# A change to a kernel

A Trainium2 kernel in raw Bass for eight cores. Each change is traced through the code before it is run; then its result is given, and at the end why.

## The inputs

From the reference program:

~~~python
D_MODEL = 2048
BATCH = 8
SEQ = 2048
DEPTH = 1
D_MIX = D_MODEL
HEAD_DIM = 64
D_ATTN = D_MIX // 2
N_Q_HEADS = D_ATTN // HEAD_DIM
N_KV_HEADS = 4
Q_PER_KV = N_Q_HEADS // N_KV_HEADS
D_KV = N_KV_HEADS * HEAD_DIM
WINDOW = 128
BLOCK = 128
ROPE_THETA = 10000.0
D_SSM = D_MIX - D_ATTN
SSM_GROUP = 16
N_SSM_GROUPS = D_SSM // SSM_GROUP
SSM_STATE = 64
D_IN = D_ATTN + 2 * D_KV + D_SSM
D_FF = ((8 * D_MODEL // 3 + 255) // 256) * 256
RMS_EPS = 1e-6
kernel_name = 'hymba_swa_sink_s5_sandwich_block'
def setup_inputs(seed: int = 0) -> dict:
    key = jax.random.key(seed)
    ks = jax.random.split(key, 24)
    f32 = jnp.float32
    def nrm(k, shape, scale):
        return jax.random.normal(k, shape, f32) * scale
    def gain(k, width):
        return 1.0 + nrm(k, (DEPTH, width), 0.05)
    G, N, P = N_SSM_GROUPS, SSM_STATE, SSM_GROUP
    x = nrm(ks[0], (BATCH, SEQ, D_MODEL), 1.0)
    positions = jnp.tile(jnp.arange(SEQ, dtype=jnp.int32)[None, :], (BATCH, 1))
    return {
        'x': x,
        'positions': positions,
        'g_pre_mix': gain(ks[1], D_MODEL),
        'w_in': nrm(ks[2], (DEPTH, D_MODEL, D_IN), D_MODEL ** -0.5),
        'sinks': nrm(ks[3], (DEPTH, N_Q_HEADS), 1.0),
        'a_re': -0.5 + nrm(ks[4], (DEPTH, G, N), 0.01),
        'a_im': math.pi * jnp.arange(N, dtype=f32)[None, None, :] + nrm(ks[5], (DEPTH, G, N), 0.01),
        'log_dt': jax.random.uniform(ks[6], (DEPTH, G), f32, math.log(1e-3), math.log(1e-1)),
        'b_re': nrm(ks[7], (DEPTH, G, N, P), (2 * P) ** -0.5),
        'b_im': nrm(ks[8], (DEPTH, G, N, P), (2 * P) ** -0.5),
        'c_re': nrm(ks[9], (DEPTH, G, P, N), (2 * N) ** -0.5),
        'c_im': nrm(ks[10], (DEPTH, G, P, N), (2 * N) ** -0.5),
        'd_skip': nrm(ks[11], (DEPTH, G, P), 1.0),
        'w_glu': nrm(ks[12], (DEPTH, D_SSM, D_SSM), D_SSM ** -0.5),
        'b_glu': nrm(ks[13], (DEPTH, D_SSM), 0.01),
        'g_attn_out': gain(ks[14], D_ATTN),
        'g_ssm_out': gain(ks[15], D_SSM),
        'w_o': nrm(ks[16], (DEPTH, D_MIX, D_MODEL), D_MIX ** -0.5),
        'g_post_mix': gain(ks[17], D_MODEL),
        'g_pre_ffn': gain(ks[18], D_MODEL),
        'w_gate': nrm(ks[19], (DEPTH, D_MODEL, D_FF), D_MODEL ** -0.5),
        'w_up': nrm(ks[20], (DEPTH, D_MODEL, D_FF), D_MODEL ** -0.5),
        'w_down': nrm(ks[21], (DEPTH, D_FF, D_MODEL), D_FF ** -0.5),
        'g_post_ffn': gain(ks[22], D_MODEL),
    }
~~~

## The kernel

This version passes the check below. Parts that the changes do not touch are left out, as marked.

~~~python
import sys
import math
import heapq
import numpy as np
from contextlib import ExitStack
import concourse.bass as bass
import concourse.mybir as mybir
from concourse.bass_utils import run_bass_kernel_spmd
F32 = mybir.dt.float32
BF16 = mybir.dt.bfloat16
I32 = mybir.dt.int32
AF = mybir.ActivationFunctionType
ALU = mybir.AluOpType
AX = mybir.AxisListType
BASE = 17408
GRAN = 32
ESZ = {F32: 4, BF16: 2, I32: 4}
N_SP_SEMS = 44
N_SW_SEMS = 24
TABLE_US = 1.4
SET_OF = {AF.Exp: (6, 0), AF.Ln: (6,), AF.Sin: (18,), AF.Silu: (18,), AF.Gelu_apprx_tanh: (11,), AF.Tanh: (0, 11, 18)}
SET_NAME = {0: "exp_and_others", 6: "natural_log_exp_and_others", 18: "silu_and_others", 11: "gelu_apprx_tanh_and_others"}
# ... lines 23 to 25 left out
    def __init__(self):
        self.deps = {}
        self.rdeps = []
        self.dma = False
        self.sem = None
        self.val = 0
        self.prev = None
        self.signal = False
        self.aset = None
        self.nb = 0
        self.load = None
class Eng:
    def __init__(self, P, name):
        self.P = P
        self.name = name
    def __getattr__(self, method):
        P, name = self.P, self.name
        def call(*args, **kw):
            return P.record(name, method, args, kw)
        return call
def _free(ap):
    n = 1
    for s, c in ap.ap[1:]:
        n *= c
    return n
def ap_bytes(ap):
    n = 1
    for s, c in ap.ap:
        n *= c
    return n * ESZ[ap.dtype]
class Prog:
# ... lines 57 to 63 left out
        self.prio = 0.0
        self.exp0 = False
        self.tag = ""
        self.V = Eng(self, "vector")
        self.A = Eng(self, "scalar")
        self.G = Eng(self, "gpsimd")
        self.T = Eng(self, "tensor")
# ... lines 71 to 112 left out
        op.prio = self.prio
# ... lines 114 to 125 left out
    def group(self):
        P = self
        class G:
            def __enter__(s):
                P.cur = P.begin("tensor")
                return P.cur
            def __exit__(s, *a):
                P.cur = None
        return G()
    def _dep(self, op, d, raw):
        if d is op:
            return
        if d.eng == op.eng and not d.dma:
            if op.eng == "tensor" or (not raw and not op.dma and not STRICT):
                op.deps.setdefault(d.idx, 0)
                return
        op.deps[d.idx] = 1
# ... lines 143 to 211 left out
    def record(self, eng, method, args, kw):
# ... lines 213 to 224 left out
        return op
    def dma(self, out, in_, q="sync", rk=(), wk=(), cast=False, **kw):
        op = self.begin(q)
        op.dma = True
        kw = dict(kw, out=out, in_=in_)
        op.calls.append(("dma_start", (), kw))
        self.track(op, (), kw, "dma")
        self.touch(op, [("d", k) for k in rk], 0xFF, False)
        self.touch(op, [("d", k) for k in wk], 0xFF, True)
        nb = max(ap_bytes(out), ap_bytes(in_))
        tr = kw.get("transpose")
        op.dur = (1.5 if tr else 0.6) if q == "sync" else 1.0
        op.nb = nb / (200.0 if tr else 250.0) / 1000.0
        return op
    def pick(self, st):
        return st[0]
# ... lines 241 to 330 left out
    def emit(self):
# ... lines 332 to 380 left out
        with ExitStack() as st:
            sems = {e: st.enter_context(nc.semaphore("es_" + e)) for e in self.order}
            for pl in pools.values():
                for s in pl:
                    sems[s] = st.enter_context(nc.semaphore("d_%s%d" % s))
# ... lines 386 to 412 left out
PE_SLACK = 0.6
SLACK = 0.2
SWITCH_PRIO = 400.0
STRICT = True
D = 2048
L = 2048
NT = 16
DFF = 5632
NFC = 44
EPS = 1e-6
INV2PI = 1.0 / (2.0 * math.pi)
TWO_PI = 2.0 * math.pi * (1.0 - 2e-7)
MAGIC = 12582912.0
KB = 1024
C_INVF = 0
C_SINK = 32
C_GSSM = 48
C_BGLU = 56
C_ARA = 64
C_AIA = 96
C_LDA = 128
C_KT = 160
C_DSK = 177
NSM = 241
GPRIO = 405.0
APR = 10.0
ADV = 0.0
LOOK = 2
def build_nc():
    nc = bass.Bass("TRN2", target_bir_lowering=False)
    def din(name, shape, dt=F32):
        return nc.dram_tensor(name, list(shape), dt, kind="ExternalInput").ap()
    def dscr(name, shape, dt):
        return nc.dram_tensor(name, list(shape), dt, kind="Internal").ap()
# ... lines 447 to 451 left out
    gvecs = din("gvecs", [5, D])
# ... lines 453 to 460 left out
    out = nc.dram_tensor("out", [L, D], F32, kind="ExternalOutput").ap()
    hscr = dscr("hscr", [L, D], F32)
    ffscr = dscr("ffscr", [1024, D], F32)
# ... lines 464 to 466 left out
    def sb(nm, off, shape, dt):
        cnt[0] += 1
        return nc.alloc_sbuf_tensor_at("%s.%d" % (nm, cnt[0]), list(shape), dt, offset=BASE + off)
    def cap(t, off, dims):
        return bass.AP(tensor=t, offset=off, ap=[list(d) for d in dims])
    P = Prog(nc)
    V, A, G, T = P.V, P.A, P.G, P.T
    with ExitStack() as st:
        ps = st.enter_context(nc.psum_tensor("ps", [128, 8, 512], F32))
        psb = ps[:, :, :].bitcast(BF16)
        XN = 0
        QO = 64 * KB
        KVO = 96 * KB
        WSO = 114 * KB
        SO = 146 * KB
        CO = 198 * KB
# ... lines 483 to 507 left out
        def col(n=1):
            c = scol[0]
            scol[0] = (c + 8) % 64
            return stat[:, c:c + n, 0]
# ... lines 512 to 515 left out
        P.prio = -1000.0
# ... lines 517 to 519 left out
        xs = [sb("xs", SO + 24 * KB + 4 * KB * i, [128, 2048], BF16) for i in range(2)]
        w_in_v = w_in.rearrange("(c p) n -> p c n", p=128)
        def load_w(slot, c0, rk=(), wk=()):
            for i in range(2):
                P.dma(ws[slot][:, 8 * i:8 * i + 8, :], w_in_v[:, 8 * i:8 * i + 8, c0:c0 + 512], q="gpsimd", rk=rk,
                      wk=[(k, i) for k in wk])
# ... lines 526 to 530 left out
        load_w(0, 1536, wk=("wu",))
        V.tensor_copy(out=identb[:, :], in_=idf[:, :])
        V.tensor_scalar(out=negib[:, :], in0=idf[:, :], scalar1=-1.0, scalar2=None, op0=ALU.mult)
# ... lines 534 to 537 left out
        V.tensor_reduce(out=ngs[:, :], in_=sm[:, C_SINK:C_SINK + 16].rearrange("p (a b) -> p a b", a=4), axis=AX.X,
                        op=ALU.max, negate=True)
        V.tensor_scalar(out=hb[:, :], in0=sm[:, C_BGLU:C_BGLU + 8], scalar1=0.5, scalar2=None, op0=ALU.mult)
        def rstd(r, ms, k=0):
            A.activation(out=r, in_=ms, func=AF.Ln, bias=epsb[:, k:k + 1])
            A.activation(out=r, in_=r, func=AF.Exp, scale=-0.5)
        def frac(dst, src, tmp):
            V.tensor_scalar(out=tmp, in0=src, scalar1=MAGIC, scalar2=MAGIC, op0=ALU.add, op1=ALU.subtract)
            V.tensor_tensor(out=dst, in0=src, in1=tmp, op=ALU.subtract)
# ... lines 547 to 566 left out
        P.prio = -500.0
        for tt in range(NT):
            xnorm(tt)
        load_w(1, 2048)
        P.prio = 50.0
# ... lines 572 to 574 left out
        V.tensor_copy(out=posf[:, :], in_=posi[:, :])
        V.tensor_tensor(out=rt0[:, :, :], in0=cap(posf, 0, [[16, 128], [1, 16], [0, 32]]),
                        in1=cap(sm, C_INVF, [[NSM, 128], [0, 16], [1, 32]]), op=ALU.mult)
        V.tensor_scalar(out=rt0[:, :, :], in0=rt0[:, :, :], scalar1=INV2PI, scalar2=None, op0=ALU.mult)
        frac(rt2[:, :, :], rt0[:, :, :], rt1[:, :, :])
        A.activation(out=rt0[:, :, :], in_=rt2[:, :, :], func=AF.Abs)
        A.activation(out=snT[:, :, 1, :], in_=rt2[:, :, :], func=AF.Sin, scale=TWO_PI)
        A.activation(out=snT[:, :, 0, :], in_=rt2[:, :, :], func=AF.Sin, scale=-TWO_PI)
        A.activation(out=cosT[:, :, :], in_=rt0[:, :, :], func=AF.Sin, scale=-TWO_PI, bias=pih[:, :])
        P.prio = -100.0
        PR = QO
# ... lines 586 to 590 left out
        LP = sb("LP", PR + 14336, [128, 2, 544], F32)
        TT_ = [sb("TT", PR + 18688 + 2304 * i, [128, 576], F32) for i in range(4)]
        Kst = sb("Kst", PR + 27904, [128, 8, 128], BF16)
        sv = [sb("sv", PR + 29952 + 128 * i, [128, 32], F32) for i in range(12)]
        RO = SO + 32 * KB
# ... lines 596 to 602 left out
        ARA, AIA, LDA = (sm[:, c:c + 32] for c in (C_ARA, C_AIA, C_LDA))
        dtA, marg, thp, nr, den, f1, f2, fre, fim, den2, f3, f4 = [s[:, :] for s in sv[:12]]
        dt_t, marg_t, thp_t, fre_t, fim_t = sv[0], sv[1], sv[2], sv[7], sv[8]
        A.activation(out=dtA, in_=LDA, func=AF.Exp)
        V.tensor_tensor(out=marg, in0=ARA, in1=dtA, op=ALU.mult)
        V.scalar_tensor_tensor(out=thp, in0=AIA, scalar=INV2PI, in1=dtA, op0=ALU.mult, op1=ALU.mult)
        t0, t1, t2, t3 = [cap(t, 0, [[576, 128], [32, 17], [1, 32]]) for t in TT_]
        kbc = cap(sm, C_KT, [[NSM, 128], [1, 17], [0, 32]])
        V.tensor_tensor(out=t0, in0=cap(marg_t, 0, [[32, 128], [0, 17], [1, 32]]), in1=kbc, op=ALU.mult)
        A.activation(out=t0, in_=t0, func=AF.Exp)
        V.tensor_tensor(out=t1, in0=cap(thp_t, 0, [[32, 128], [0, 17], [1, 32]]), in1=kbc, op=ALU.mult)
        frac(t1, t1, t2)
        V.tensor_copy(out=f8[:, :], in_=TT_[1][:, 512:544])
        V.tensor_copy(out=rho8[:, :], in_=TT_[0][:, 512:544])
        A.activation(out=t2, in_=t1, func=AF.Abs)
        A.activation(out=t3, in_=t1, func=AF.Sin, scale=TWO_PI)
        A.activation(out=t2, in_=t2, func=AF.Sin, scale=-TWO_PI, bias=pih[:, :])
        LPr = LP[:, 0, :].rearrange("p (k q) -> p k q", q=32)
        LPi = LP[:, 1, :].rearrange("p (k q) -> p k q", q=32)
        V.tensor_tensor(out=LPr, in0=t0, in1=t2, op=ALU.mult)
        V.tensor_tensor(out=LPi, in0=t0, in1=t3, op=ALU.mult)
        lre, lim = LP[:, 0, 288:320], LP[:, 1, 288:320]
        V.tensor_scalar(out=nr, in0=lre, scalar1=-1.0, scalar2=None, op0=ALU.add)
        V.tensor_tensor(out=den, in0=ARA, in1=ARA, op=ALU.mult)
        V.tensor_tensor(out=den2, in0=AIA, in1=AIA, op=ALU.mult)
        V.tensor_tensor(out=den, in0=den, in1=den2, op=ALU.add)
        V.reciprocal(out=den, in_=den)
        V.tensor_tensor(out=f1, in0=nr, in1=ARA, op=ALU.mult)
        V.tensor_tensor(out=f2, in0=lim, in1=AIA, op=ALU.mult)
        V.tensor_tensor(out=f1, in0=f1, in1=f2, op=ALU.add)
        V.tensor_tensor(out=fre, in0=f1, in1=den, op=ALU.mult)
        V.tensor_tensor(out=f3, in0=lim, in1=ARA, op=ALU.mult)
        V.tensor_tensor(out=f4, in0=nr, in1=AIA, op=ALU.mult)
        V.tensor_tensor(out=f3, in0=f3, in1=f4, op=ALU.subtract)
        V.tensor_tensor(out=fim, in0=f3, in1=den, op=ALU.mult)
        def v16(ap_):
            return ap_.rearrange("p (q n) -> p q n", n=16)
# ... lines 640 to 643 left out
        V.tensor_tensor(out=u0, in0=Br, in1=frb, op=ALU.mult)
        V.tensor_tensor(out=u1, in0=Bi, in1=fib, op=ALU.mult)
        V.tensor_tensor(out=v16(Bb[:, 0, :]), in0=u0, in1=u1, op=ALU.subtract)
        V.tensor_tensor(out=u0, in0=Bi, in1=frb, op=ALU.mult)
        V.tensor_tensor(out=u1, in0=Br, in1=fib, op=ALU.mult)
        V.tensor_tensor(out=v16(Bb[:, 1, :]), in0=u0, in1=u1, op=ALU.add)
        A.activation(out=Bh[:, :, :], in_=Bb[:, :, :], func=AF.Copy)
        A.activation(out=Cf[:, 1, :], in_=Cf[:, 1, :], func=AF.Copy, scale=-1.0)
        def prep(b):
            q0 = 4 * b
            def lk(ri, k0, nk):
                return cap(LP, 544 * ri + 32 * k0 + q0, [[1088, 128], [1, 4], [32, nk], [0, 16]])
            def bc(t, ri, nk):
                return cap(t, 512 * ri + 16 * q0, [[1024, 128], [16, 4], [0, nk], [1, 16]])
            def o(t, nk):
                return cap(t, 0, [[576, 128], [16 * nk, 4], [16, nk], [1, 16]])
            def oA(ri):
                return cap(A1s[b % 2], 128 * ri, [[1024, 128], [256, 4], [16, 8], [1, 16]])
            def oC(ri):
                return cap(CLs[b % 3], 144 * ri, [[1152, 128], [288, 4], [16, 9], [1, 16]])
# ... lines 664 to 692 left out
        def bank3():
            bk = pj[0] % 3
            pj[0] += 1
            return bk
        def proj_u(h):
            sl = ws[h % 2]
            for tb in range(4):
                for blk in range(4):
                    bk = bank3()
                    with P.group():
                        for c in range(16):
                            T.matmul(ps[:, bk, :], lhsT=sl[:, c, blk * 128:(blk + 1) * 128],
                                     rhs=xnT[:, c, tb * 512:(tb + 1) * 512], start=(c == 0), stop=(c == 15))
                    A.activation(out=ust[:, blk, :, tb * 64:(tb + 1) * 64],
                                 in_=ps[:, bk, :].rearrange("p (c j) -> p j c", j=8), func=AF.Copy)
            for blk in range(4):
                c0 = (4 * h + blk) * 128
                P.dma(uscr[:, c0:c0 + 128, :].rearrange("j p c -> p j c"), ust[:, blk, :, :], wk=[("u", 4 * h + blk)])
        RK = WSO + 16 * KB
        rbuf = []
        for o_ in (RK, RK + 3072):
# ... lines 714 to 718 left out
        nh_ = [0]
        def load_h(segs, rk=()):
            w = wh[nh_[0] % 2]
            nh_[0] += 1
            o_ = 0
            for c0, n in segs:
                P.dma(w[:, :, o_:o_ + n], w_in_v[:, :, c0:c0 + n], q="gpsimd", rk=rk)
                o_ += n
            return w
        def rope(bk, tt):
            rr, rA, rB = rbuf[tt % 2]
            A.activation(out=rr[:, :], in_=ps[:, bk, 0:256], func=AF.Copy)
            V.tensor_tensor(out=rA[:, :], in0=rr[:, :], in1=cap(cosT, tt * 32, [[512, 128], [0, 8], [1, 32]]), op=ALU.mult)
            rv = rB[:, :].rearrange("p (h t d) -> p h t d", t=2, d=32)
            pv = rr[:, :].rearrange("p (h t d) -> p h t d", t=2, d=32)
            for t_ in range(2):
                G.tensor_tensor(out=rv[:, :, t_, :], in0=pv[:, :, 1 - t_, :],
                                in1=cap(snT, tt * 64 + 32 * t_, [[1024, 128], [0, 4], [1, 32]]), op=ALU.mult)
        def proj_h(kind, w, i0=0):
            for tt in range(NT):
# ... lines 739 to 753 left out
                else:
                    E_ = G if i0 < 4 else V
# ... lines 756 to 768 left out
        def ssm_tab(q):
            y, k = ytmp[q % 2], ktmp[q % 2]
            tf, tb_ = tabF[q % 2], tabB[q % 2]
            A.activation(out=y[:, :], in_=ctab[:, :], func=AF.Copy, scale=f8[:, q:q + 1])
            G.tensor_scalar(out=k[:, :], in0=y[:, :], scalar1=MAGIC, scalar2=MAGIC, op0=ALU.add, op1=ALU.subtract)
            G.tensor_tensor(out=y[:, :], in0=y[:, :], in1=k[:, :], op=ALU.subtract)
            A.activation(out=k[:, :], in_=y[:, :], func=AF.Abs)
            A.activation(out=tf[:, 1, :], in_=y[:, :], func=AF.Sin, scale=TWO_PI)
            A.activation(out=tf[:, 0, :], in_=k[:, :], func=AF.Sin, scale=-TWO_PI, bias=pih[:, :])
            A.activation(out=tb_[:, 1, :], in_=y[:, :], func=AF.Sin, scale=TWO_PI)
            A.activation(out=tb_[:, 2, :], in_=y[:, :], func=AF.Sin, scale=-TWO_PI)
            A.activation(out=tb_[:, 0, :], in_=k[:, :], func=AF.Sin, scale=-TWO_PI, bias=pih[:, :])
        def ssm_pair(q):
# ... lines 782 to 787 left out
            AT, CL, KT, U = A1Ts[b8 % 3], CLs[b8 % 3], KTs[b8 % 3], uring[b8 % 2]
            tf, tb_ = tabF[q % 2], tabB[q % 2]
            pa, pb = pab[q % 2]
            R = Rb
# ... lines 792 to 833 left out
        zraw = [sb("zraw", SO + 32 * KB + 4096 * i, [128, 8, 256], BF16) for i in range(2)]
        zT = [sb("zT", SO + 16 * KB * (1 - h), [128, 8, 1024], BF16) for h in range(2)]
        wglu = [sb("wglu", o_, [128, 4, 1024], BF16) for o_ in (WSO, WSO + 24 * KB)]
        sgb = sb("sgb", SO + 48 * KB, [128, 512], F32)
        sqb = [sb("sqb", SO + 50 * KB + 1024 * i, [128, 512], BF16) for i in range(2)]
        def zconv():
            for b in range(8):
                zr = zraw[b % 2]
                P.dma(zr[:, :, :], zscr[:, b * 128:(b + 1) * 128, :].rearrange("j p c -> p j c"),
                      rk=[("z", b, j) for j in range(8)], wk=[("zr", b)])
                for h in range(2):
                    bk = 4 + 2 * h
                    with P.group():
                        for k in range(4):
                            T.matmul(ps[:, bk + k // 2, (k % 2) * 256:(k % 2) * 256 + 256], lhsT=identb[:, :],
                                     rhs=zr[:, 2 * k:2 * k + 2, h * 128:(h + 1) * 128], start=True, stop=True)
                    A.activation(out=zT[h][:, b, :].rearrange("p (c j) -> p c j", j=8),
                                 in_=ps[:, bk:bk + 2, :].rearrange("p a (j c) -> p c (a j)", c=128), func=AF.Gelu_apprx_tanh)
        def glu():
            n = 0
            for tb in range(4):
                zt = zT[tb // 2]
                zs = slice((tb % 2) * 512, (tb % 2) * 512 + 512)
                ts_ = slice(tb * 512, (tb + 1) * 512)
                for e8 in range(8):
                    bk = (0, 1, 4)[n % 3]
                    sg, sq = (sgb[:, :], ps[:, bk, :])[n % 2], sqb[n % 2]
                    n += 1
                    with P.group():
                        for c in range(8):
                            T.matmul(ps[:, bk, :], lhsT=wglu[c // 4][:, c % 4, e8 * 128:(e8 + 1) * 128], rhs=zt[:, c, zs],
                                     start=(c == 0), stop=(c == 7))
                    A.activation(out=sg, in_=ps[:, bk, :], func=AF.Tanh, scale=0.5, bias=hb[:, e8:e8 + 1])
                    V.scalar_tensor_tensor(out=M1[:, e8, ts_], in0=sg, scalar=1.0, in1=zt[:, e8, zs], op0=ALU.add,
                                           op1=ALU.mult)
                    if e8 % 4 == 0:
                        G.tensor_tensor(out=sq[:, :], in0=M1[:, e8, ts_], in1=M1[:, e8, ts_], op=ALU.mult)
                    else:
                        A.activation(out=sq[:, :], in_=M1[:, e8, ts_], func=AF.Square)
                    with P.group():
                        T.matmul(ps[:, 5, :], lhsT=onesb[:, :], rhs=sq[:, :], start=(e8 == 0), stop=(e8 == 7))
                rstd(rbc[:, :], ps[:, 5, :], 1)
# ... lines 876 to 878 left out
        AO = SO + 32 * KB
        Pb = [sb("Pb", o_, [128, 4, 2, 128], BF16) for o_ in (AO, AO + 2048, AO + 14 * KB)]
        PT = [sb("PT", AO + 4096 + 2048 * i, [128, 8, 128], BF16) for i in range(2)]
        attn = sb("attn", AO + 8192, [128, 1024], F32)
        anb = sb("anb", AO + 12288, [128, 1024], BF16)
        def attention(tt):
            tsl = slice(tt * 128, (tt + 1) * 128)
            s_ = ast[tt % 2]
            for a in range(2):
                for b in range(2):
                    j = 2 * a + b
                    rows = slice(64 * b, 64 * b + 64)
                    pb_, pt_ = Pb[(4 * tt + j) % 3], PT[j % 2]
                    sb0 = 2 + 2 * (j % 2) if tt >= LOOK else 2
                    with P.group():
                        for i in range(4):
                            T.matmul(ps[:, sb0 + i // 2, (i % 2) * 256:(i % 2) * 256 + 256], lhsT=qT[rows, 4 * a + i, tsl],
                                     rhs=kT[rows, a, tt * 128:tt * 128 + 256], start=True, stop=True)
                    sc = ps[:, sb0:sb0 + 2, :]
                    mx, nm = s_[:, j:j + 1], s_[:, 4 + j:5 + j]
                    V.tensor_reduce(out=mx, in_=sc, axis=AX.XY, op=ALU.max, negate=True)
                    V.tensor_scalar(out=nm, in0=mx, scalar1=0.125, scalar2=ngs[:, j:j + 1], op0=ALU.mult, op1=ALU.min)
                    A.activation(out=pb_[:, :, :, :].rearrange("p (a b) k q -> p a (b k q)", a=2), in_=sc, func=AF.Exp, bias=nm,
                                 scale=0.125)
                    G.affine_select(out=pb_[:, :, 0, :], in_=pb_[:, :, 0, :], pattern=[[0, 4], [1, 128]],
                                    compare_op=ALU.is_gt, fill=0.0, base=0, channel_multiplier=-1)
                    G.affine_select(out=pb_[:, :, 1, :], in_=pb_[:, :, 1, :], pattern=[[0, 4], [-1, 128]],
                                    compare_op=ALU.is_ge, fill=0.0, base=0, channel_multiplier=1)
                    P.dma(pt_[:, :, :], pb_[:, :, :, :].rearrange("p a b c -> p (a b c)"), transpose=True)
                    with P.group():
                        for i in range(4):
                            for kb in range(2):
# ... lines 911 to 914 left out
                V.tensor_tensor(out=sev, in0=sm[:, C_SINK + 8 * a:C_SINK + 8 * a + 8].rearrange("p (j i) -> p j i", j=2),
                                in1=cap(s_, 4 + 2 * a, [[48, 128], [1, 2], [0, 4]]), op=ALU.add)
                A.activation(out=se, in_=se, func=AF.Exp)
                po = ps[:, 6:8, 0:260].rearrange("p b (i d) -> p b i d", d=65)
                dn = s_[:, 24 + 8 * a:32 + 8 * a]
                V.tensor_tensor(out=dn.rearrange("p (j i) -> p j i", j=2), in0=po[:, :, :, 64], in1=sev, op=ALU.add)
                V.reciprocal(out=dn, in_=dn)
                V.tensor_tensor(out=attn[:, a * 512:(a + 1) * 512].rearrange("p (b i d) -> p b i d", b=2, d=64),
                                in0=po[:, :, :, 0:64], in1=cap(s_, 24 + 8 * a, [[48, 128], [4, 2], [1, 4], [0, 64]]), op=ALU.mult)
            ms, r = col(), col()
            A.activation(out=anb[:, :], in_=attn[:, :], func=AF.Square, scale=1.0 / 32.0, accum_out=ms)
            rstd(r, ms)
            A.activation(out=attn[:, :], in_=attn[:, :], func=AF.Copy, scale=r)
            G.tensor_tensor(out=anb[:, :], in0=attn[:, :], in1=gat[:, :], op=ALU.mult)
            P.dma(qT[:, :, tsl], anb[:, :], transpose=True)
        Wo = [sb("Wo", o_, [128, 2, 2048], BF16) for o_ in (0, 8 * KB, 16 * KB, 24 * KB, WSO + 8 * KB, WSO + 16 * KB, SO + 16 * KB,
                                                            SO + 24 * KB)]
        xr = sb("xr", SO, [128, 2048], F32)
        Ab = sb("Ab", SO + 8 * KB, [128, 2048], F32)
        gpm = sb("gpm", WSO, [128, 2048], F32)
        gpf = sb("gpf", WSO + 24 * KB, [128, 2048], F32)
        hn = sb("hn", SO + 48 * KB, [128, 2048], BF16)
        hnT = sb("hnT", 32 * KB, [128, 16, 2048], BF16)
        w_o_v = w_o.rearrange("(c p) n -> p c n", p=128)
        def load_wo(k):
            for i in range(2):
                P.dma(Wo[k][:, :, i * 1024:(i + 1) * 1024], w_o_v[:, 2 * k:2 * k + 2, i * 1024:(i + 1) * 1024], q="gpsimd",
                      rk=[("zr", b) for b in range(8)])
        junk = [sb("junk", CO + 4096 + 1024 * i, [128, 512], BF16) for i in range(2)]
        def oproj(tt):
            tsl = slice(tt * 128, (tt + 1) * 128)
            P.dma(xr[:, :], x[tt * 128:(tt + 1) * 128, :])
            ss = col(4)
            for cb in range(4):
                cs = slice(cb * 512, (cb + 1) * 512)
                for h in range(2):
                    with P.group():
                        for c in range(8 * h, 8 * h + 8):
                            l_ = qT[:, c, tsl] if c < 8 else M1[:, c - 8, tsl]
                            T.matmul(ps[:, cb % 2, :], lhsT=l_, rhs=Wo[c // 2][:, c % 2, cs], start=(c == 0), stop=(c == 15))
                A.activation(out=junk[cb % 2][:, :], in_=ps[:, cb % 2, :], func=AF.Square, scale=1.0 / math.sqrt(D),
                             accum_out=ss[:, cb:cb + 1])
                V.tensor_tensor(out=Ab[:, cs], in0=ps[:, cb % 2, :], in1=gpm[:, cs], op=ALU.mult)
            ms, r = col(), col()
            V.tensor_reduce(out=ms, in_=ss, axis=AX.X, op=ALU.add)
            rstd(r, ms)
            V.scalar_tensor_tensor(out=xr[:, :], in0=Ab[:, :], scalar=r, in1=xr[:, :], op0=ALU.mult, op1=ALU.add)
            P.dma(hscr[tsl, :], xr[:, :], wk=[("h", tt)])
            m2, r2 = col(), col()
            A.activation(out=hn[:, :], in_=xr[:, :], func=AF.Square, scale=1.0 / math.sqrt(D), accum_out=m2)
            rstd(r2, m2)
            V.scalar_tensor_tensor(out=hn[:, :], in0=xr[:, :], scalar=r2, in1=gpf[:, :], op0=ALU.mult, op1=ALU.mult)
            P.dma(hnT[:, :, tsl], hn[:, :], transpose=True)
        WA = [KVO, SO + 32 * KB]
        wgt = [sb("wgt", o_, [128, 16, 256], BF16) for o_ in WA]
        wup = [sb("wup", o_ + 8 * KB, [128, 16, 256], BF16) for o_ in WA]
        wdn = [sb("wdn", WA[i // 4] + 4 * KB * (i % 4), [128, 4, 512], BF16) for i in range(8)]
        gpo = sb("gpo", 16 * KB, [128, 2048], F32)
        ev = [sb("ev", 24 * KB + 2048 * i, [128, 512], F32) for i in range(4)]
        ho = [112 * KB, CO, CO + 2 * KB] + [114 * KB + 2 * KB * i for i in range(32)] + [2 * KB * i for i in range(8)] + [SO + 48 * KB]
        hid = [sb("hid", o_, [128, 1024], BF16) for o_ in ho]
        hf = sb("hf", 32 * KB, [128, 16, 1024], F32)
        hf2 = sb("hf2", 32 * KB, [128, 8, 2048], F32)
        hring = [sb("hring", o_, [128, 2048], F32) for o_ in [24 * KB] + [WSO + 8 * KB * i for i in range(4)] + [WA[0]]]
        wg_v = w_gate.rearrange("(c p) n -> p c n", p=128)
        wu_v = w_up.rearrange("(c p) n -> p c n", p=128)
        wd_v = w_down.rearrange("(f p) n -> p f n", p=128)
        nd = [0]
        ne = [0]
        fss = sb("fss", c1 + 1536, [128, 16, 4], F32)
        def gate_up(blk):
            for s in range(22):
                wg, wu = wgt[(s + blk) % 2], wup[(s + blk) % 2]
                P.dma(wg[:, :, :], wg_v[:, :, s * 256:(s + 1) * 256], q="gpsimd")
                P.dma(wu[:, :, :], wu_v[:, :, s * 256:(s + 1) * 256], q="gpsimd", wk=[("gu", blk, s)])
                for f in range(2):
                    fc = 2 * s + f
                    b0 = 4 * (fc % 2)
                    for k, w in ((0, wg), (2, wu)):
                        for tb in range(2):
                            t0_ = blk * 1024 + tb * 512
                            with P.group():
                                for c in range(16):
                                    T.matmul(ps[:, b0 + k + tb, :], lhsT=w[:, c, f * 128:(f + 1) * 128],
                                             rhs=hnT[:, c, t0_:t0_ + 512], start=(c == 0), stop=(c == 15))
                    for tb in range(2):
                        sg = ev[ne[0] % 4]
                        ne[0] += 1
                        A.activation(out=sg[:, :], in_=ps[:, b0 + tb, :], func=AF.Silu)
                        V.tensor_tensor(out=hid[fc][:, tb * 512:(tb + 1) * 512], in0=sg[:, :], in1=ps[:, b0 + 2 + tb, :],
                                        op=ALU.mult)
        def load_dn(f, cs):
            w = wdn[nd[0] % 8]
            nd[0] += 1
            P.dma(w[:, :, :], wd_v[:, 4 * f:4 * f + 4, cs], q="gpsimd")
            return w
        def down(blk):
            for db in range(4):
                cs = slice(db * 512, (db + 1) * 512)
                last = 5 if blk == 1 and db == 3 else 9
                for fq in range(last + 1):
                    chunk = [load_dn(f, cs) for f in (range(last, 11) if fq == last else (fq,))]
                    for t in range(8):
                        with P.group():
                            for k, w in enumerate(chunk):
                                for f4 in range(4):
                                    fc = 4 * (fq + k) + f4
                                    T.matmul(ps[:, t, :], lhsT=hid[fc][:, t * 128:(t + 1) * 128], rhs=w[:, f4, :],
                                             start=(fc == 0), stop=(fc == NFC - 1))
                        if fq != last:
                            continue
                        tt = 8 * blk + t
                        if blk == 0:
                            e_ = ev[ne[0] % 4]
                            ne[0] += 1
                            V.tensor_tensor(out=e_[:, :], in0=ps[:, t, :], in1=gpo[:, cs], op=ALU.mult)
                            P.dma(ffscr[t * 128:(t + 1) * 128, cs], e_[:, :], wk=[("f", t, db)])
                            A.activation(out=ps[:, t, :], in_=ps[:, t, :], func=AF.Square, scale=1.0 / math.sqrt(D),
                                         accum_out=fss[:, tt, db:db + 1])
                            continue
                        A.activation(out=junk[t % 2][:, :], in_=ps[:, t, :], func=AF.Square, scale=1.0 / math.sqrt(D),
                                     accum_out=fss[:, tt, db:db + 1])
                        V.tensor_tensor(out=hf2[:, t, cs], in0=ps[:, t, :], in1=gpo[:, cs], op=ALU.mult)
                        if db == 3:
                            epi1(t)
        def rs_of(tt):
            ms, r = col(), col()
            V.tensor_reduce(out=ms, in_=fss[:, tt, :], axis=AX.X, op=ALU.add)
            rstd(r, ms)
            return r
        def epi0(t):
            k = t % 2
            fb, hb2 = hf[:, 4 * k:4 * k + 4, 0:512], hf[:, 8 + 4 * k:12 + 4 * k, 0:512]
            rows = slice(t * 128, (t + 1) * 128)
            P.dma(fb, ffscr[rows, :].rearrange("p (a n) -> p a n", a=4), rk=[("f", t, db) for db in range(4)] + [("gu", 1, 3 + 2 * t)])
            P.dma(hb2, hscr[rows, :].rearrange("p (a n) -> p a n", a=4), rk=[("h", t)])
            r = rs_of(t)
            V.scalar_tensor_tensor(out=fb, in0=fb, scalar=r, in1=hb2, op0=ALU.mult, op1=ALU.add)
            P.dma(out[rows, :].rearrange("p (a n) -> p a n", a=4), fb)
        def epi1(t):
            tt = 8 + t
            h_ = hring[t % 6]
            rows = slice(tt * 128, (tt + 1) * 128)
            P.dma(h_[:, :], hscr[rows, :], rk=[("h", tt)])
            r = rs_of(tt)
            cs = slice(0, 1408)
            V.scalar_tensor_tensor(out=hf2[:, t, cs], in0=hf2[:, t, cs], scalar=r, in1=h_[:, cs], op0=ALU.mult, op1=ALU.add)
            P.dma(out[rows, cs], hf2[:, t, cs])
            cs = slice(1408, 2048)
            A.activation(out=hf2[:, t, cs], in_=hf2[:, t, cs], func=AF.Copy, scale=r)
            G.tensor_tensor(out=hf2[:, t, cs], in0=hf2[:, t, cs], in1=h_[:, cs], op=ALU.add)
            P.dma(out[rows, cs], hf2[:, t, cs])
        P.prio = 0.0
        proj_u(0)
        P.prio = 100.0
        proj_u(1)
        for b in range(3):
            P.prio = -90.0 if b == 0 else 5.0 + b
            prep(b)
        for q in range(32):
            P.prio = 10.0 + q
            ssm_pair(q)
            if q % 4 == 3 and q < 20:
                P.prio = q - 4.0
                prep(q // 4 + 3)
        V.memset(kT[:, :, 0:128], 0.0)
        V.memset(v1[:, 0, :, :], 0.0)
        V.memset(v1[:, 1:17, :, 64:65], 1.0)
        ur = [("ur", 1, j) for j in range(8)]
        P.prio = 200.0
        proj_h("v", load_h(((1280, 256),), ur))
        P.prio = 210.0
        proj_h("k", load_h(((1024, 256),), ur))
        for a in range(4):
            P.prio = 220.0 + 10 * a
            c0 = 512 * (a // 2) + 128 * (a % 2)
            proj_h("q", load_h(((c0, 128), (c0 + 256, 128))), 2 * a)
        P.prio = 255.0
        wgv = w_glu.rearrange("(c p) n -> p c n", p=128)
        for i in (1, 0):
            P.dma(wglu[i][:, :, :], wgv[:, 4 * i:4 * i + 4, :], q="gpsimd")
        P.prio = 215.0
        zconv()
        P.prio = 400.0
        P.dma(gat[:, :], gvecs[4:5, 0:1024].partition_broadcast(128))
        P.exp0 = True
        P.prio = GPRIO
        glu()
        for tt in range(LOOK):
            P.prio = 400.0 + APR * tt
            attention(tt)
        P.exp0 = False
        for k in range(8):
            load_wo(k)
        P.prio = 500.0
        P.dma(gpm[:, :], gvecs[1:2, :].partition_broadcast(128))
        P.dma(gpf[:, :], gvecs[2:3, :].partition_broadcast(128))
        for tt in range(NT):
            P.prio = 510.0 + 10 * tt - ADV
            if tt + LOOK < NT:
                attention(tt + LOOK)
            P.prio = 515.0 + 10 * tt
            oproj(tt)
        P.prio = 700.0
        P.dma(gpo[:, :], gvecs[3:4, :].partition_broadcast(128))
        P.prio = 800.0
        gate_up(0)
        down(0)
        P.prio = 900.0
        gate_up(1)
        P.prio = 1000.0
        for t in range(8):
            epi0(t)
        P.prio = 900.0
        down(1)
        ms_ = P.schedule()
        P.emit()
    return nc
def _host_layouts(inp):
    f32 = np.float32
    sm = np.zeros((128, NSM), f32)
    half = 32
    sm[:, C_INVF:C_INVF + 32] = (np.float32(10000.0) ** (-np.arange(half, dtype=f32) / np.float32(half))).astype(f32)[None, :]
    sm[:, C_SINK:C_SINK + 16] = inp["sinks"][0][None, :]
    sm[:, C_GSSM:C_GSSM + 8] = inp["g_ssm_out"][0].reshape(8, 128).T
    sm[:, C_BGLU:C_BGLU + 8] = inp["b_glu"][0].reshape(8, 128).T
    sm[:, C_KT:C_KT + 17] = np.concatenate([np.arange(7, -1, -1), np.arange(0, 9)]).astype(f32)[None, :]
    sm[:, C_DSK:C_DSK + 64] = np.tile(inp["d_skip"][0].T, (8, 1))
    a_re, a_im, ldt = inp["a_re"][0], inp["a_im"][0], inp["log_dt"][0]
    b2 = np.zeros((128, 2, 32, 16), f32)
    c2 = np.zeros((128, 2, 32, 16), f32)
    for b in range(2):
        rows = slice(64 * b, 64 * b + 64)
        sm[rows, C_ARA:C_ARA + 32] = a_re[b::2, :].T
        sm[rows, C_AIA:C_AIA + 32] = a_im[b::2, :].T
        sm[rows, C_LDA:C_LDA + 32] = np.broadcast_to(ldt[b::2][None, :], (64, 32))
        b2[rows, 0] = inp["b_re"][0][b::2].transpose(1, 0, 2)
        b2[rows, 1] = inp["b_im"][0][b::2].transpose(1, 0, 2)
        c2[rows, 0] = inp["c_re"][0][b::2].transpose(2, 0, 1)
        c2[rows, 1] = inp["c_im"][0][b::2].transpose(2, 0, 1)
    gv = np.zeros((5, D), f32)
    gv[0] = inp["g_pre_mix"][0]
# ... lines 1157 to 1160 left out
    return {
        "smalls": sm, "gvecs": gv, "ident": np.eye(128, dtype=f32),
        "ctab": np.broadcast_to(np.arange(256, dtype=f32)[None, :], (128, 256)).copy(),
        "b2": b2.reshape(128, 2, 512), "c2": c2.reshape(128, 2, 512),
# ... lines 1165 to 1168 left out
def kernel(**inputs):
    inp = {k: np.asarray(v) for k, v in inputs.items()}
    shared = _host_layouts(inp)
    nc = build_nc()
    in_maps = []
    for c in range(8):
        m = dict(shared)
        m["x"] = np.ascontiguousarray(inp["x"][c])
        m["pos"] = np.ascontiguousarray(inp["positions"][c].astype(np.int32).reshape(16, 128).T)
        in_maps.append(m)
    res = run_bass_kernel_spmd(nc, in_maps, core_ids=list(range(8)))
    return np.stack([np.asarray(r["out"], dtype=np.float32) for r in res.results], axis=0)
~~~

## The check

Each version is built for the chip and then run in the instruction-level simulator with its race detector on. The run must end, and the outputs must be finite and agree with the reference within bounds. A version can fail by a data race, a semaphore race, a deadlock, NaN or inf, wrong values, a read of memory that it has not written, or a refusal by the build. The simulator fills memory that was never written with NaN and refuses most reads of bytes that still belong to an earlier tile.

## Change 1, to the kernel above

~~~diff
--- before.py
+++ after.py
@@ -965,50 +965,106 @@
             rstd(r2, m2)
             V.scalar_tensor_tensor(out=hn[:, :], in0=xr[:, :], scalar=r2, in1=gpf[:, :], op0=ALU.mult, op1=ALU.mult)
             P.dma(hnT[:, :, tsl], hn[:, :], transpose=True)
-        WA = [KVO, SO + 32 * KB]
-        wgt = [sb("wgt", o_, [128, 16, 256], BF16) for o_ in WA]
-        wup = [sb("wup", o_ + 8 * KB, [128, 16, 256], BF16) for o_ in WA]
-        wdn = [sb("wdn", WA[i // 4] + 4 * KB * (i % 4), [128, 4, 512], BF16) for i in range(8)]
-        gpo = sb("gpo", 16 * KB, [128, 2048], F32)
-        ev = [sb("ev", 24 * KB + 2048 * i, [128, 512], F32) for i in range(4)]
-        ho = [112 * KB, CO, CO + 2 * KB] + [114 * KB + 2 * KB * i for i in range(32)] + [2 * KB * i for i in range(8)] + [SO + 48 * KB]
+        HT = 32 * KB
+        raw = [[sb("raw", o_, [128, 16, 256], BF16) for o_ in oo] for oo in ((96 * KB, 8 * KB), (96 * KB, 176 * KB))]
+        wsm = [[sb("wsm", o_, [128, 5, 8, 128], BF16) for o_ in oo] for oo in ((104 * KB, 16 * KB), (104 * KB, 184 * KB))]
+        xe = [[sb("xe", o_ * KB, [128, 8, 512], BF16) for o_ in oo] for oo in ((178, 186, 0), (0, 8, 16))]
+        wdn = [sb("wdn", o_ * KB, [128, 4, 512], BF16) for o_ in (176, 180, 184, 188, 96, 100, 104, 108)]
+        EVO = ((176, 198, 200, 122, 124, 26, 28, 30, 194, 196), (198, 200, 122, 124, 194, 196, 24, 26, 28, 30))
+        ev = [[sb("ev", o_ * KB, [128, 512], F32) for o_ in oo] for oo in EVO]
+        gpos = [sb("gpo", o_ * KB, [128, 2048], F32) for o_ in (0, 194)]
+        ho = [126 * KB + 2 * KB * i for i in range(25)] + [114 * KB + 2 * KB * i for i in range(4)]
+        ho += [HT + 4 * KB * i + 2 * KB for i in range(15)]
         hid = [sb("hid", o_, [128, 1024], BF16) for o_ in ho]
-        hf = sb("hf", 32 * KB, [128, 16, 1024], F32)
-        hf2 = sb("hf2", 32 * KB, [128, 8, 2048], F32)
-        hring = [sb("hring", o_, [128, 2048], F32) for o_ in [24 * KB] + [WSO + 8 * KB * i for i in range(4)] + [WA[0]]]
+        hf = sb("hf", HT, [128, 16, 1024], F32)
+        hfl = [sb("hfl", o_ * KB, [128, 4, 512], F32) for o_ in (0, 8, 16, 24)]
+        hring = [sb("hring", o_ * KB, [128, 4, 512], F32) for o_ in (96, 126, 134, 142, 150, 158)]
+        xscr = dscr("xscr", [128, 16, 1024], BF16)
         wg_v = w_gate.rearrange("(c p) n -> p c n", p=128)
         wu_v = w_up.rearrange("(c p) n -> p c n", p=128)
         wd_v = w_down.rearrange("(f p) n -> p f n", p=128)
-        nd = [0]
+        nd = [4]
         ne = [0]
         fss = sb("fss", c1 + 1536, [128, 16, 4], F32)
+        def hft(t):
+            return hf[:, 4 * t:4 * t + 4, 0:512] if t < 4 else hfl[t - 4][:, :, :]
+        def next_ev(blk, lo=0):
+            n = len(ev[blk]) - lo
+            ne[0] += 1
+            return ev[blk][lo + ne[0] % n][:, :]
+        XB = ((hnT[:, 0:8, 0:512], hnT[:, 0:8, 512:1024]), (hnT[:, 8:16, 0:512], hnT[:, 8:16, 512:1024]))
+        def xspill():
+            for i in range(4):
+                P.dma(xscr[:, 4 * i:4 * i + 4, :], hnT[:, 4 * i:4 * i + 4, 1024:2048], wk=[("xs", i)])
+        def xload():
+            for i in range(4):
+                P.dma(hnT[:, 4 * i:4 * i + 4, 0:1024], xscr[:, 4 * i:4 * i + 4, :], rk=[("xs", i)])
+        def xcomb(blk):
+            n1, n2, n3 = [t[:, :, :] for t in xe[blk]]
+            (b11, b12), (b21, b22) = XB
+            def half(o_, i0, i1, op):
+                for h in range(2):
+                    hs = slice(4 * h, 4 * h + 4)
+                    V.tensor_tensor(out=o_[:, hs, :], in0=i0[:, hs, :], in1=i1[:, hs, :], op=op)
+            half(n2, b11, b12, ALU.add)
+            half(b12, b12, b22, ALU.subtract)
+            half(n1, b21, b11, ALU.subtract)
+            half(b21, b21, b22, ALU.add)
+            half(n3, b11, b22, ALU.add)
+        pbk = [0]
+        def product(lhs, rhs):
+            bk = pbk[0] % 8
+            pbk[0] += 1
+            with P.group():
+                for c in range(8):
+                    T.matmul(ps[:, bk, :], lhsT=lhs(c), rhs=rhs[:, c, :], start=(c == 0), stop=(c == 7))
+            return ps[:, bk, :]
+        def unit(blk, u, w_v, s):
+            par = (u + blk) % 2
+            r, m = raw[blk][par], wsm[blk][par]
+            P.dma(r[:, :, :], w_v[:, :, s * 256:(s + 1) * 256], q="gpsimd", wk=[("gu", blk, u)])
+            a11, a21 = r[:, 0:8, 0:128], r[:, 0:8, 128:256]
+            a12, a22 = r[:, 8:16, 0:128], r[:, 8:16, 128:256]
+            V.tensor_tensor(out=m[:, 0, :, :], in0=a11, in1=a22, op=ALU.add)
+            V.tensor_tensor(out=m[:, 1, :, :], in0=a21, in1=a11, op=ALU.subtract)
+            V.tensor_tensor(out=m[:, 2, :, :], in0=a21, in1=a22, op=ALU.add)
+            V.tensor_tensor(out=m[:, 3, :, :], in0=a11, in1=a12, op=ALU.add)
+            G.tensor_tensor(out=m[:, 4, :, :], in0=a12, in1=a22, op=ALU.subtract)
+            n1, n2, n3 = xe[blk]
+            (b11, b12), (b21, b22) = XB
+            c21, c12, c11, c22 = [next_ev(blk) for _ in range(4)]
+            A.activation(out=c21, in_=product(lambda c: r[:, 8 + c, 128:256], n1), func=AF.Copy)
+            A.activation(out=c12, in_=product(lambda c: r[:, c, 0:128], b12), func=AF.Copy)
+            G.tensor_tensor(out=c11, in0=c21, in1=c12, op=ALU.add)
+            V.tensor_tensor(out=c11, in0=c11, in1=product(lambda c: m[:, 0, c, :], n3), op=ALU.add)
+            V.tensor_tensor(out=c21, in0=c21, in1=product(lambda c: m[:, 2, c, :], b11), op=ALU.add)
+            G.tensor_tensor(out=c22, in0=c11, in1=c21, op=ALU.subtract)
+            V.tensor_tensor(out=c12, in0=c12, in1=product(lambda c: m[:, 3, c, :], b22), op=ALU.add)
+            G.tensor_tensor(out=c11, in0=c11, in1=c12, op=ALU.subtract)
+            V.tensor_tensor(out=c22, in0=c22, in1=product(lambda c: m[:, 1, c, :], n2), op=ALU.add)
+            V.tensor_tensor(out=c11, in0=c11, in1=product(lambda c: m[:, 4, c, :], b21), op=ALU.add)
+            return c21, c12, c11, c22
         def gate_up(blk):
             for s in range(22):
-                wg, wu = wgt[(s + blk) % 2], wup[(s + blk) % 2]
-                P.dma(wg[:, :, :], wg_v[:, :, s * 256:(s + 1) * 256], q="gpsimd")
-                P.dma(wu[:, :, :], wu_v[:, :, s * 256:(s + 1) * 256], q="gpsimd", wk=[("gu", blk, s)])
-                for f in range(2):
-                    fc = 2 * s + f
-                    b0 = 4 * (fc % 2)
-                    for k, w in ((0, wg), (2, wu)):
-                        for tb in range(2):
-                            t0_ = blk * 1024 + tb * 512
-                            with P.group():
-                                for c in range(16):
-                                    T.matmul(ps[:, b0 + k + tb, :], lhsT=w[:, c, f * 128:(f + 1) * 128],
-                                             rhs=hnT[:, c, t0_:t0_ + 512], start=(c == 0), stop=(c == 15))
-                    for tb in range(2):
-                        sg = ev[ne[0] % 4]
-                        ne[0] += 1
-                        A.activation(out=sg[:, :], in_=ps[:, b0 + tb, :], func=AF.Silu)
-                        V.tensor_tensor(out=hid[fc][:, tb * 512:(tb + 1) * 512], in0=sg[:, :], in1=ps[:, b0 + 2 + tb, :],
-                                        op=ALU.mult)
+                if blk == 1 and s % 3 != 2 and s < 12:
+                    sv_ = P.prio
+                    P.prio = sv_ + 100.0
+                    epi0(2 * (s // 3) + s % 3, 2 * s)
+                    P.prio = sv_
+                sg = unit(blk, 2 * s, wg_v, s)
+                for g in sg:
+                    A.activation(out=g, in_=g, func=AF.Silu)
+                up = unit(blk, 2 * s + 1, wu_v, s)
+                for k, (f, t) in enumerate(((1, 0), (0, 1), (0, 0), (1, 1))):
+                    V.tensor_tensor(out=hid[2 * s + f][:, 512 * t:512 * t + 512], in0=sg[k], in1=up[k], op=ALU.mult)
         def load_dn(f, cs):
             w = wdn[nd[0] % 8]
             nd[0] += 1
             P.dma(w[:, :, :], wd_v[:, 4 * f:4 * f + 4, cs], q="gpsimd")
             return w
         def down(blk):
+            gpo = gpos[blk]
+            P.dma(gpo[:, :], gvecs[3:4, :].partition_broadcast(128))
             for db in range(4):
                 cs = slice(db * 512, (db + 1) * 512)
                 last = 5 if blk == 1 and db == 3 else 9
@@ -1025,16 +1081,15 @@
                             continue
                         tt = 8 * blk + t
                         if blk == 0:
-                            e_ = ev[ne[0] % 4]
-                            ne[0] += 1
-                            V.tensor_tensor(out=e_[:, :], in0=ps[:, t, :], in1=gpo[:, cs], op=ALU.mult)
-                            P.dma(ffscr[t * 128:(t + 1) * 128, cs], e_[:, :], wk=[("f", t, db)])
+                            e_ = next_ev(0, 1)
+                            V.tensor_tensor(out=e_, in0=ps[:, t, :], in1=gpo[:, cs], op=ALU.mult)
+                            P.dma(ffscr[t * 128:(t + 1) * 128, cs], e_, wk=[("f", t, db)])
                             A.activation(out=ps[:, t, :], in_=ps[:, t, :], func=AF.Square, scale=1.0 / math.sqrt(D),
                                          accum_out=fss[:, tt, db:db + 1])
                             continue
                         A.activation(out=junk[t % 2][:, :], in_=ps[:, t, :], func=AF.Square, scale=1.0 / math.sqrt(D),
                                      accum_out=fss[:, tt, db:db + 1])
-                        V.tensor_tensor(out=hf2[:, t, cs], in0=ps[:, t, :], in1=gpo[:, cs], op=ALU.mult)
+                        V.tensor_tensor(out=hft(t)[:, db, :], in0=ps[:, t, :], in1=gpo[:, cs], op=ALU.mult)
                         if db == 3:
                             epi1(t)
         def rs_of(tt):
@@ -1042,11 +1097,11 @@
             V.tensor_reduce(out=ms, in_=fss[:, tt, :], axis=AX.X, op=ALU.add)
             rstd(r, ms)
             return r
-        def epi0(t):
+        def epi0(t, u):
             k = t % 2
-            fb, hb2 = hf[:, 4 * k:4 * k + 4, 0:512], hf[:, 8 + 4 * k:12 + 4 * k, 0:512]
+            fb, hb2 = hf[:, 4 * k:4 * k + 4, 512:1024], hf[:, 8 + 4 * k:12 + 4 * k, 512:1024]
             rows = slice(t * 128, (t + 1) * 128)
-            P.dma(fb, ffscr[rows, :].rearrange("p (a n) -> p a n", a=4), rk=[("f", t, db) for db in range(4)] + [("gu", 1, 3 + 2 * t)])
+            P.dma(fb, ffscr[rows, :].rearrange("p (a n) -> p a n", a=4), rk=[("f", t, db) for db in range(4)] + [("gu", 1, u)] * (u > 0))
             P.dma(hb2, hscr[rows, :].rearrange("p (a n) -> p a n", a=4), rk=[("h", t)])
             r = rs_of(t)
             V.scalar_tensor_tensor(out=fb, in0=fb, scalar=r, in1=hb2, op0=ALU.mult, op1=ALU.add)
@@ -1055,15 +1110,14 @@
             tt = 8 + t
             h_ = hring[t % 6]
             rows = slice(tt * 128, (tt + 1) * 128)
-            P.dma(h_[:, :], hscr[rows, :], rk=[("h", tt)])
+            P.dma(h_[:, :, :], hscr[rows, :].rearrange("p (a n) -> p a n", a=4), rk=[("h", tt)])
             r = rs_of(tt)
-            cs = slice(0, 1408)
-            V.scalar_tensor_tensor(out=hf2[:, t, cs], in0=hf2[:, t, cs], scalar=r, in1=h_[:, cs], op0=ALU.mult, op1=ALU.add)
-            P.dma(out[rows, cs], hf2[:, t, cs])
-            cs = slice(1408, 2048)
-            A.activation(out=hf2[:, t, cs], in_=hf2[:, t, cs], func=AF.Copy, scale=r)
-            G.tensor_tensor(out=hf2[:, t, cs], in0=hf2[:, t, cs], in1=h_[:, cs], op=ALU.add)
-            P.dma(out[rows, cs], hf2[:, t, cs])
+            o_ = hft(t)
+            V.scalar_tensor_tensor(out=o_[:, 0:3, :], in0=o_[:, 0:3, :], scalar=r, in1=h_[:, 0:3, :], op0=ALU.mult, op1=ALU.add)
+            P.dma(out[rows, 0:1536].rearrange("p (a n) -> p a n", a=3), o_[:, 0:3, :])
+            A.activation(out=o_[:, 3, :], in_=o_[:, 3, :], func=AF.Copy, scale=r)
+            G.tensor_tensor(out=o_[:, 3, :], in0=o_[:, 3, :], in1=h_[:, 3, :], op=ALU.add)
+            P.dma(out[rows, 1536:2048], o_[:, 3, :])
         P.prio = 0.0
         proj_u(0)
         P.prio = 100.0
@@ -1116,16 +1170,18 @@
             P.prio = 515.0 + 10 * tt
             oproj(tt)
         P.prio = 700.0
-        P.dma(gpo[:, :], gvecs[3:4, :].partition_broadcast(128))
+        xcomb(0)
+        xspill()
         P.prio = 800.0
         gate_up(0)
+        P.prio = 790.0
+        xload()
+        P.prio = 850.0
+        xcomb(1)
+        P.prio = 800.0
         down(0)
         P.prio = 900.0
         gate_up(1)
-        P.prio = 1000.0
-        for t in range(8):
-            epi0(t)
-        P.prio = 900.0
         down(1)
         ms_ = P.schedule()
         P.emit()
~~~

### Trace

1. The hunks, in order.
 - FFN buffers are re-laid: `raw`, `wsm`, `xe`, `wdn`, `ev`, `gpos`, `ho`, `hfl`, `hring`, and DRAM `xscr`.
 - `nd` now starts at 4. New helpers are `hft`, `next_ev`, `xspill`, `xload`, `xcomb`, `product` and `unit`.
 - `gate_up` becomes seven products per 256 weight columns, with `epi0` calls inside it.
 - `down` loads its own `gpo` and takes evacuation buffers from `next_ev(0, 1)` or `hft(t)`.
 - `epi0` moves to the second half of each `hf` row. `epi1` works on four 512-column pieces.
 - The driver adds `xcomb(0)`, `xspill()`, `xload()` and `xcomb(1)`, and drops the old `gpo` DMA and the trailing `epi0` loop.

2. Is the algebra right? `xcomb` makes n2=b11+b12, b12'=b12-b22, n1=b21-b11 (before b21 changes), b21'=b21+b22, n3=b11+b22. In `unit`, c21 starts as a22(b21-b11), and `m[2]` on b11 adds (a21+a22)b11, leaving a21b11+a22b21. c12 is a11(b12-b22)+(a11+a12)b22, leaving a11b12+a12b22. c11 gathers both starting terms and (a11+a22)(b11+b22). c22 takes c11-c21 before c12 is subtracted from c11, then adds (a21-a11)(b11+b12). c11 ends with (a12-a22)(b21+b22). All four are correct. The returned order c21, c12, c11, c22 matches `((1,0),(0,1),(0,0),(1,1))`.

3. Are operands legal? `product` writes 512 fp32 columns, one bank, with `start` at c=0 and `stop` at c=7; banks rotate by `pbk[0] % 8`. Each Vector add has one PSUM input and one SBUF input. The GpSimd instructions use only `raw`, `wsm` and `ev`, all in SBUF. The Trainium skill bars GpSimd from PSUM, and none of these touches it.

4. Does `hid` destroy activations? A row of `hnT` is 4 KB per c, with tokens 1024 and up in its second 2 KB. `ho` has 25 slots from 126 KB to 176 KB, 4 from 114 KB to 122 KB, and 15 at `HT + 4 * KB * i + 2 * KB`. That is 44. The last 15 overwrite tokens 1024:2048 of c=0..14. `xspill` is recorded before `gate_up(0)` and covers c=0..15; `xload` brings them into columns 0:1024 under keys `("xs", i)`. The spill closes this question.

5. Buffers during `gate_up(0)`, in KB: raw 96-104 and 8-16; wsm 104-114 and 16-26; xe 178-186, 186-194 and 0-8; ev 176, 198, 200, 122, 124, 26, 28, 30, 194, 196. These are disjoint. During `gate_up(1)`: raw 96-104 and 176-184; wsm 104-114 and 184-194; xe 0-8, 8-16 and 16-24; ev 24-32, 122-126, 194-202. These are disjoint too.

6. The interval between the two passes needs the recorded order:
 `gate_up(0)`, `xload()`, `xcomb(1)`, `down(0)`, `gate_up(1)`.
 `xcomb(1)` writes `n1, n2, n3 = [t[:, :, :] for t in xe[blk]]`, with offsets `(0, 8, 16)` for block 1. So `half(n1, b21, b11, ALU.subtract)` fills bytes 0 to 8192 of the region: 8 x 512 x 2 = 8192.
 `down(0)` then records `gpo = gpos[blk]` and `P.dma(gpo[:, :], gvecs[3:4, :].partition_broadcast(128))`. `gpos` uses offsets `(0, 194)`, so `gpos[0]` has 2048 x 4 = 8192 bytes, also from 0. The overlap is complete.

7. Can n1 be consumed before this DMA, or rewritten after it? Its only reader is `product(lambda c: r[:, 8 + c, 128:256], n1)` in `unit(1, ...)`, called from `gate_up(1)`, recorded after `down(0)`. No other `xcomb(1)` follows. `gate_up(1)` writes raw, wsm, ev, hid and, through `epi0`, `hf` and `stat`, none at 0-8 KB. First unit: n1 is read after the gain load. Middle unit u=22 and last unit u=43: same bytes, still the gain. All 44 units use it.
 Priority 850 against 800 looks as if `xcomb(1)` could be deferred. The bodies of `track` and `schedule` are left out. If overlapping writes keep recorded order, the DMA lands last. If `xcomb(1)` were moved behind the DMA, n1 would instead destroy the gain for `down(0)`, whose four `db` passes read `gpo[:, cs]`. One 8 KB range cannot hold both, since `down(0)` needs the gain up to db=3 and n1 has no later writer.

8. What does the matmul see? The gains are fp32 values 1 + 0.05 times a normal. Read as bf16, each word gives a high half near 1 and a low half made of low mantissa bits. Those bits are practically arbitrary, so a low half has exponent field 255 with chance about 1/256. Over 2048 words, about 8 halves are inf or NaN, and others are enormous. The broadcast puts each on all 128 partitions. A NaN makes its output column NaN; an inf times weights of both signs also sums to NaN. c21 carries this into c11 and c22, through `Silu`, into `hid`, and `down(1)` spreads it along token columns into `out`.

9. The remaining places.
 - `epi0` uses `hf[:, ..., 512:1024]`, overlapping `hid[29]` onward. Its last call is at s=10 and `hid[29]` is written at s=14; the earlier `down(0)` readers are recorded first. Tiles t=0..7 come from s=0,1,3,4,6,7,9,10, so all eight are covered.
 - For s > 0 its key `("gu", 1, 2*s)` is read before `unit(1, 2*s)` writes it. That makes the later weight load follow the read in recorded order, and no backward edge is visible.
 - In the final chunk `nd` is 4+44+33+5=86, so slots are 6,7,0,1,2,3, at 104-112 and 176-192 KB. `hring[0]` at 96-104 misses them. The other rings end at 166 KB, and `hid[20]` begins there.
 - `hft(t)` for t<4 uses the first 2 KB of each row and so spares the `hid` slots. For t=4..7 it uses 0-32 KB, free once the block 1 combinations and ev buffers are done.
 - `gpos[1]` at 194-202 KB is loaded after `gate_up(1)`, stopping at `junk` (202 KB).

10. Weighing: the loss of n1 does not depend on a race. With byte-range dependencies in recorded order, the accesses are properly ordered and the contents are wrong, so a race report is less likely than bad data. Finite wrong values would need about eight expected non-finite halves to be absent. A complaint over the aliased name is possible, but the bytes have been written by the gain DMA. The forecast is NaN in block 1 of the FFN, from `gpos[0]` replacing `xe[1][0]`.

Verdict before the run: it produces NaN or inf (chance of passing: 4 in 100).

### Result

The version read memory that it had not written, or went out of bounds.

~~~text
RuntimeError: Attempt to read data for sbuf tensor xe.148_190 (id: 153) accessed memory that's potentially conflicting with
  - gpo.179_221 (line 469, 
~~~

## Trying a fix

Steps 6 and 7 found it. Allocation order makes `xe.148_190` `xe[1][0]`, n1, and `gpo.179_221`, 31 allocations later, `gpos[0]`; the message is cut after line 469. Recording `xcomb(1)` after `down(0)` lets the range serve both in turn, without another 8 KB.

~~~diff
--- before.py
+++ after.py
@@ -1177,8 +1177,8 @@
         P.prio = 790.0
         xload()
+        P.prio = 800.0
+        down(0)
         P.prio = 850.0
         xcomb(1)
-        P.prio = 800.0
-        down(0)
         P.prio = 900.0
         gate_up(1)
~~~

The n1 write now follows every `gpo` read of `down(0)`, and nothing else writes 0-8 KB before `down(1)`. The reload stays early, in row halves that `hid` does not use; n2 and n3 at 8-24 KB meet no buffer of `down(0)`. The remaining risks are an alias hidden behind the first error, and the rounding of the bf16 sums in the seven-product scheme against bounds that are not printed. Both look smaller than the chance of passing. Chance of passing: 84 in 100.

The patched version passed the check.

The run confirms that order alone clears the refusal, and that the rounding of the bf16 sums stays within the bounds; the patched version was not run on a chip. The patch cures the fault. It gives up finishing n1, and finishing the update of b21 after it, while `down(0)` runs. Moving `gpos[0]` to 194 KB, with `down(0)` kept off the `ev` buffers there, would keep that overlap by the printed offsets; no run tested it.

## Why change 1 failed

The deciding rule comes from the check and its message: for most reads written bytes are not enough, they must still belong to the tile that is read. By the code, a chip would be harmed too, since block 1 would multiply by gain bytes in place of n1 (not run). The old kernel was protected because its `gpo` at 16 KB served both blocks and no `xe` existed.

The trace in hindsight. Steps 6 and 7 found the cause; the outcome forecast from it was wrong, since the read was refused before any NaN was reported. Step 10 is false in its forecast, "The forecast is NaN in block 1", and in its dismissal, "but the bytes have been written by the gain DMA": bytes written by `gpo` still fail a read through `xe`. Step 3 is false in "Each Vector add has one PSUM input": the five in `unit` that take a `product` do, while the four Vector instructions building `m[:, 0]` to `m[:, 3]` (three adds and one subtract) and those of `xcomb` read two SBUF slices. Its sentence that the GpSimd instructions use only `raw`, `wsm` and `ev` holds for `unit` alone: the changed GpSimd add in `epi1` uses `hft(t)` and `hring`, which are in SBUF too, so it is legal. Step 7's order rested on the left-out `track` and `schedule`; the message fits the gain DMA landing after `xcomb(1)`, and the patched version passed with the two recorded the other way round. Step 8's NaN estimate was not run. The trace named no second fault, and the patched version showed none.

To carry over. When operands are computed ahead of a phase recorded between them and their readers, compare every buffer that phase writes, loads of constants included, with their byte ranges. In this check most reads through a tile whose bytes another tile has since written are refused before their values matter.
